# A change to a kernel

A Trainium2 kernel in Tile. Each change is traced through the code before it is run; then its result is given, and at the end why.

## The inputs

From the reference program:

~~~python
D_MODEL = 2048
BATCH = 1
SEQ = 512
DEPTH = 1
D_HGRN = D_MODEL // 2
HGRN_HEAD_DIM = 128
HGRN_HEADS = D_HGRN // HGRN_HEAD_DIM
D_CONV = D_MODEL - D_HGRN
D_MIX = D_HGRN + D_CONV
CONV_WIDTH = 3
CHUNK = 64
D_FF = -(-8 * D_MODEL // (3 * 256)) * 256
EPS = 1e-6
SPLIT_SIZES = (D_HGRN, D_HGRN, D_HGRN, D_HGRN, D_HGRN, D_CONV, D_CONV, D_CONV)
D_IN_PROJ = sum(SPLIT_SIZES)
SPLIT_OFFSETS = [int(o) for o in np.cumsum(SPLIT_SIZES)[:-1]]
kernel_name = "bidir_hgrn2_shortconv_hybrid"
_drawn_inputs = setup_inputs
def setup_inputs(seed: int = 0) -> dict:
    key = jax.random.key(seed)
    ks = jax.random.split(key, 12)
    f32 = jnp.float32
    nrm = lambda k, shape, fan_in: jax.random.normal(k, shape, f32) * (fan_in ** -0.5)
    return {
        "x": jax.random.normal(ks[0], (BATCH, SEQ, D_MODEL), f32),
        "attn_norm_w": 1.0 + 0.02 * jax.random.normal(ks[1], (DEPTH, D_MODEL), f32),
        "w_in": nrm(ks[2], (DEPTH, D_MODEL, D_IN_PROJ), D_MODEL),
        "lb_fwd": 0.1 * jax.random.normal(ks[3], (DEPTH, D_HGRN), f32),
        "lb_bwd": 0.1 * jax.random.normal(ks[4], (DEPTH, D_HGRN), f32),
        "hgrn_norm_w": 1.0 + 0.02 * jax.random.normal(ks[5], (DEPTH, D_HGRN), f32),
        "conv_w": nrm(ks[6], (DEPTH, CONV_WIDTH, D_CONV), CONV_WIDTH),
        "w_out": nrm(ks[7], (DEPTH, D_MIX, D_MODEL), D_MIX),
        "ffn_norm_w": 1.0 + 0.02 * jax.random.normal(ks[8], (DEPTH, D_MODEL), f32),
        "w_gate_up": nrm(ks[9], (DEPTH, D_MODEL, 2 * D_FF), D_MODEL),
        "w_down": nrm(ks[10], (DEPTH, D_FF, D_MODEL), D_FF),
        "final_norm_w": 1.0 + 0.02 * jax.random.normal(ks[11], (D_MODEL,), f32),
    }
def setup_inputs(seed=0):
    import zlib
    import numpy as np
    out = dict(_drawn_inputs(seed))
    spreads = {}
    factors = {'hgrn_norm_w': 7.588, 'ffn_norm_w': 4.744, 'final_norm_w': 2.903}
    for name, (base, spread) in spreads.items():
        noise = np.random.default_rng([zlib.crc32(name.encode()), seed]).standard_normal(out[name].shape)
        drawn = base * np.exp(spread * noise) if base else spread * noise
        out[name] = __import__('jax').numpy.asarray(drawn.astype(out[name].dtype))
    for name, factor in factors.items():
        out[name] = (out[name] * factor).astype(out[name].dtype)
    return out
~~~

## The kernel

This version passes the check below. Parts that the changes do not touch are left out, as marked.

~~~python
import math
from contextlib import ExitStack
import concourse.bass as bass
import concourse.tile as tile
from concourse import mybir
F32 = mybir.dt.float32
F32R = mybir.dt.float32r
I32 = mybir.dt.int32
AF = mybir.ActivationFunctionType
ALU = mybir.AluOpType
PSUM = bass.MemoryType.PSUM
DRAM = bass.MemoryType.DRAM
P = 128
T = 512
DM = 2048
KT = DM // P
NH = 8
NCV = 8
WORK = 2
CG = 3
DFF = 5632
FT = DFF // P
EPS = 1e-6
H = T // 2
QW = 8 * P
NJ = [8, 8, 6]
PDELAY, PRATE = 4, 4
PLAIN = [(), (1, 2, 4), (), ()]
RAWB, HLB = 4, 5
SPN, TPN, HPN = 39, 9, 19
C_ATT, C_LBF, C_LBB, C_HN, C_CV, C_FFN, C_FIN = 0, 16, 24, 32, 40, 64, 80
NSM = 96
def vap(t, off, dims):
    a = t[:]
    return bass.AP(a.tensor, a.offset + off, [list(a.ap[0])] + [list(d) for d in dims])
class K:
    def __init__(self, ctx, tc):
        self.tc, self.nc, self.ctx = tc, tc.nc, ctx
        self.n = 0
        self.const = self.pool(ctx, "const", 1)
        self.wp = self.pool(ctx, "wp", 3)
        self.dp = self.pool(ctx, "dp", 1, DRAM)
    def pool(self, ctx, name, bufs, space=None, **kw):
        if space is not None:
            kw["space"] = space
        return ctx.enter_context(self.tc.tile_pool(name=name, bufs=bufs, **kw))
    def nm(self, s):
        self.n += 1
        return f"{s}_{self.n}"
    def slot(self, dt=F32, pool=None):
        return (pool or self.tp).tile([P, T], dt, tag="s", name=self.nm("s"))
    def bank(self, tag):
        return self.ps.tile([P, T], F32, tag=tag, name=self.nm(tag), bufs=self.banks[tag])
    def constants(self, small):
        nc = self.nc
        c = self.const
        self.mhalf = c.tile([P, 4], F32, name="mhalf")
        nc.vector.memset(self.mhalf, -0.5)
        warm = c.tile([P, 4], F32, name="warm")
        nc.scalar.activation(warm, self.mhalf, AF.Sigmoid)
        self.sm = c.tile([P, NSM], F32, name="sm")
        nc.scalar.dma_start(out=self.sm, in_=small)
        self.ones = c.tile([P, P], F32, name="ones")
        nc.gpsimd.memset(self.ones, 1.0)
        self.ident = c.tile([P, P], F32, name="ident")
        self.block_diag(self.ident, 1)
    def block_diag(self, e, B):
        nc = self.nc
        n = P // B
        nc.gpsimd.affine_select(e, self.ones, [[-B, n], [0, B]], ALU.is_ge, 0.0, 0, 1)
        nc.gpsimd.affine_select(e, e, [[B, n], [0, B]], ALU.is_ge, 0.0, B - 1, -1)
    def rec_constants(self, pool):
# ... lines 73 to 75 left out
        for lb in range(7):
            if lb < 6:
                e = pool.tile([P, P], F32, tag="eq", name=f"eq{lb}", bufs=2)
# ... lines 79 to 81 left out
            m = pool.tile([P, P], I32, name=f"mask{lb}")
# ... lines 83 to 85 left out
        d = pool.tile([P, 16], F32, name="lb_d")
        lb = self.sm[:, C_LBF:C_LBF + 16]
        nc.vector.tensor_tensor(out=d, in0=lb, in1=lb, op=ALU.subtract)
        base = pool.tile([P, 16], F32, name="lb_base")
        nc.vector.memset(base, math.e)
        ex = pool.tile([P, 16], F32, name="lb_e")
        nc.gpsimd.tensor_tensor(out=ex, in0=base, in1=d, op=ALU.pow)
        rs = pool.tile([P, 16], F32, name="lb_r")
        nc.vector.reciprocal(out=rs, in_=ex)
        nc.vector.tensor_tensor(out=ex, in0=ex, in1=rs, op=ALU.mult)
        self.lb = pool.tile([P, 16], F32, name="lb")
        nc.vector.tensor_tensor(out=self.lb, in0=ex, in1=ex, op=ALU.subtract)
        self.omlb = pool.tile([P, 16], F32, name="omlb")
        nc.vector.tensor_scalar(out=self.omlb, in0=self.lb, scalar1=-1.0, scalar2=1.0,
                                op0=ALU.mult, op1=ALU.add)
    def sub(self, out, a, b):
        self.nc.vector.tensor_tensor(out=out, in0=a, in1=b, op=ALU.subtract)
    def add(self, out, a, b):
        self.nc.vector.tensor_tensor(out=out, in0=a, in1=b, op=ALU.add)
    def mul(self, out, a, b):
        self.nc.vector.tensor_tensor(out=out, in0=a, in1=b, op=ALU.mult)
    def split(self, hi, lo, src):
        self.nc.scalar.copy(hi, src)
        self.sub(lo, src, hi.bitcast(F32))
    def split_scaled(self, hi, lo, src, w):
        self.nc.scalar.activation(hi, src, AF.Copy, scale=w)
        self.nc.vector.scalar_tensor_tensor(out=lo, in0=src, scalar=w, in1=hi.bitcast(F32),
                                            op0=ALU.mult, op1=ALU.subtract)
    def hl(self, src, w=None, pool=None):
        pool = pool or self.sp
        hi, lo = self.slot(F32R, pool), self.slot(F32R, pool)
        if w is None:
            self.split(hi, lo, src)
        else:
            self.split_scaled(hi, lo, src, w)
        return hi, lo
    def load(self, dram, n=DM, pieces=1):
        raw = self.wp.tile([P, DM], F32, tag="raw", name=self.nm("raw"), bufs=RAWB)
        c = n // pieces
        for i in range(pieces):
            s = slice(i * c, (i + 1) * c)
            self.nc.sync.dma_start(out=raw[:, s], in_=dram[:, s])
        return raw
    def wsplit(self, src, n=QW, pieces=1):
        hi = self.wp.tile([P, QW], F32R, tag="hi", name=self.nm("hi"), bufs=HLB)
        lo = self.wp.tile([P, QW], F32R, tag="lo", name=self.nm("lo"), bufs=HLB)
        c = n // pieces
        for i in range(pieces):
            s = slice(i * c, (i + 1) * c)
            self.split(hi[:, s], lo[:, s], src[:, s])
        return hi, lo
    def weights(self, dram, n=DM, pieces=1):
        raw = self.load(dram, n, pieces)
        p = max(1, pieces * QW // n)
        return [self.wsplit(raw[:, c:min(c + QW, n)], min(QW, n - c), p) for c in range(0, n, QW)]
    def mm3(self, out, ahi, alo, bhi, blo, start, stop, **kw):
        mm = self.nc.tensor.matmul
        mm(out, ahi, bhi, start=start, stop=False, **kw)
        mm(out, ahi, blo, start=False, stop=False, **kw)
        mm(out, alo, bhi, start=False, stop=stop, **kw)
    def gemm(self, ws, act, tick=None):
        ps = self.bank("g")
        n = len(act)
        for i, (k, (ah, al)) in enumerate(act):
            hi, lo = ws[k // 8]
            s = slice((k % 8) * P, (k % 8 + 1) * P)
            self.mm3(ps, hi[:, s], lo[:, s], ah, al, i == 0, i == n - 1)
            if tick:
                tick()
        return ps
    def rstd_steps(self, sq, n, tn=T, plus=None, over=None, fill=lambda n: None):
        nc = self.nc
        g = tn // P
        ps = self.bank("m")
        for i in range(g):
            nc.tensor.matmul(ps[:, i:i + 1], sq[:, i * P:(i + 1) * P], self.ones[:, 0:1],
                             start=True, stop=True)
        yield from self.rstd_sums(ps, n, tn, plus, over, fill)
    def rstd_sums(self, ps, n, tn=T, plus=None, over=None, fill=lambda n: None):
        nc = self.nc
        g = tn // P
        ms = self.const.tile([P, 4], F32, tag="rs_ms", name=self.nm("ms"), bufs=2)
        fill(3)
        if plus is not None:
            self.add(ms, ps[:, :g], plus)
        nc.vector.tensor_scalar(out=ms[:, :g], in0=ps[:, :g] if plus is None else ms, scalar1=1.0 / n, scalar2=EPS,
                                op0=ALU.mult, op1=ALU.add)
        rc = self.const.tile([P, 4], F32, tag="rs_rc", name=self.nm("rc"), bufs=2)
        nc.gpsimd.tensor_tensor(out=rc[:, :g], in0=ms[:, :g], in1=self.mhalf[:, :g], op=ALU.pow)
        if over is not None:
            nc.vector.reciprocal(out=ms[:, :g], in_=over[:, :g])
            self.mul(rc[:, :g], rc[:, :g], ms[:, :g])
        fill(2)
        diag = self.slot()
        nc.vector.tensor_tensor(
            out=vap(diag, 0, [[P, g], [1, P]]), in0=vap(self.ident, 0, [[0, g], [1, P]]),
            in1=vap(rc, 0, [[1, g], [0, P]]), op=ALU.mult)
        yield
        pb = self.bank("m")
        nc.tensor.matmul(pb[:, :tn], self.ones, diag[:, :tn], start=True, stop=True)
        yield rc, pb
    def stationary(self, Kt, B):
        kc = self.slot()
        self.nc.scalar.copy(vap(kc, 0, [[2 * B, T // (2 * B)], [B, 2], [1, B]]),
                            vap(Kt, 0, [[2 * B, T // (2 * B)], [T + B, 2], [1, B]]))
        return kc
    def recurrence(self, q, Kt, T1, V, res):
        nc = self.nc
        rp = self.rp
        Qt = rp.tile([P, 2, T], F32, tag="Q", name=self.nm("Q"))
        self.mul(Qt[:, 0, :], q, T1[:, 1, :])
        self.mul(Qt[:, 1, :], q, T1[:, 0, :])
        A = rp.tile([P, 4, T], F32, tag="A", name=self.nm("A"))
        kd = self.slot()
        self.add(kd, Kt[:, 0, :], Kt[:, 1, :])
        self.mul(kd, kd, q)
        kc = self.stationary(Kt, 1)
        yield
        yield
        dc = self.bank("m")
        for g in range(4):
            nc.tensor.matmul(dc[:, g:g + 1], kd[:, g * P:(g + 1) * P], self.ones[:, 0:1],
                             start=True, stop=True)
        Ad = vap(A, 0, [[T + P, 4], [1, P]])
        self.mul(Ad, vap(self.ident, 0, [[0, 4], [1, P]]), vap(dc, 0, [[1, 4], [0, P]]))
        Tl, n = T1, T
        for lb in range(9):
            B = 1 << lb
# ... lines 214 to 226 left out
            else:
                for d in range(2):
                    ps = self.bank("r")
                    tq = 256 * (1 - d)
                    for j in range(2):
                        s = 2 * d + j
                        nc.tensor.matmul(ps[:, j * 256:(j + 1) * 256],
                                         Kt[:, d, s * P:(s + 1) * P],
                                         Qt[:, 1 - d, tq:tq + 256], start=True, stop=True)
                    nc.scalar.copy(A[:, 2 * d:2 * d + 2, tq:tq + 256],
                                   vap(ps, 0, [[256, 2], [1, 256]]))
                break
            np_ = T // (2 * B)
            kap = vap(Kt, 0, [[T + B, 2], [2 * B, np_], [1, B]])
            self.mul(kap, kap, vap(Tl, 1, [[n - 1, 2], [2, np_], [0, B]]))
            if 2 * B < P:
                kc = self.stationary(Kt, 2 * B)
            qb = vap(Qt, 0, [[2 * B, np_], [1, B]])
            self.mul(qb, qb, vap(Tl, n + 1, [[2, np_], [0, B]]))
            qf = vap(Qt, T + B, [[2 * B, np_], [1, B]])
            self.mul(qf, qf, vap(Tl, 0, [[2, np_], [0, B]]))
            if B < P:
                Tn = rp.tile([P, 2, n // 2], F32, tag=f"T{n // 2}", name=self.nm("T"))
                self.mul(Tn, vap(Tl, 0, [[n, 2], [2, n // 2]]), vap(Tl, 1, [[n, 2], [2, n // 2]]))
                Tl, n = Tn, n // 2
                nc.vector.copy_predicated(Ad, vap(self.masks[lb], 0, [[0, 4], [1, P]]),
                                          vap(ps, 0, [[P, 4], [1, P]]))
            else:
                nc.scalar.copy(vap(A, P, [[1280, 2], [384, 2], [1, P]]),
                               vap(ps, 0, [[256, 2], [128, 2], [1, P]]))
            yield
        yield
        po = self.bank("r")
        for s in range(4):
            nc.tensor.matmul(po, V[s], A[:, s, :], start=(s == 0), stop=(s == 3))
        res.append(po)
def body(tc, xT, small, wi, wp, wo, wg, wd, out):
    with ExitStack() as ctx:
        k = K(ctx, tc)
        k.constants(small)
        k.sp = k.pool(ctx, "sp", SPN)
        k.tp = k.pool(ctx, "tp", TPN)
        k.ps = k.pool(ctx, "ps", 1, PSUM)
        k.banks = {"g": 4, "r": 3, "m": 1}
        x1d = k.dp.tile([KT, P, T], F32, name="x1d")
        fd = k.dp.tile([4, 8, P, T], F32, name="fd")
        md = k.dp.tile([KT, P, T], F32, name="md")
        gd = k.dp.tile([NH, P, T], F32, name="gd")
        vd = k.dp.tile([8, P, 256], F32, name="vd")
        hfd = k.dp.tile([3, 8, 7, P, T], F32, name="hfd")
        E = mybir.EngineType
        by_hand = {E.PE, E.DVE, E.Activation}
        k.R = k.slot(pool=k.sp)
        k.rk = k.const.tile([P, 4], F32, name="rk")
        k.xsum = k.const.tile([P, 4], F32, name="xsum")
        k.ssum = k.slot(pool=k.sp)
        with ExitStack() as hctx:
            k.hp = k.pool(hctx, "hp0", HPN)
            with tc.manual_schedule(engines=by_hand):
                hT, F = start(k, xT, wi, vd)
                ws = stream(k, hT, F, xT, wp, gd, md)
        with tc.manual_schedule(engines={E.PE}):
            mhl = heads(k, ctx, hT, ws, wi, wp, gd, vd, md)
        forms, rho = out_proj(k, xT, mhl, wo, x1d, fd)
        with tc.manual_schedule(engines=by_hand):
            ffn(k, forms, fd, rho, wg, wd, hfd, x1d, out)
def start(k, xT, wi, vd):
    nc = k.nc
    col = lambda i: k.sm[:, i:i + 1]
    neg = k.const.tile([P, 8], F32, name="neg")
    nc.vector.tensor_scalar_mul(out=neg, in0=k.sm[:, C_ATT + 8:C_ATT + 16], scalar1=-1.0)
    hT, F = {}, {}
    order = [j + 4 * i for i in (0, 2, 1, 3) for j in range(4)]
    squares = []
    def columns():
        n, sq = squares.pop(0)
        for i in range(4):
            nc.tensor.matmul(sums[:, i:i + 1], sq[:, i * P:(i + 1) * P], k.ones[:, 0:1],
                             start=False, stop=n == KT - 1, skip_group_check=True)
    def forms(j, xa, xb):
        w = col(C_ATT + 8 + j)
        stt = nc.vector.scalar_tensor_tensor
        b11, b12, b21, b22 = xa[:, :H], xa[:, H:], xb[:, :H], xb[:, H:]
        nc.scalar.activation(xa, xa, AF.Copy, scale=col(C_ATT + j))
        yield
        k.sub(b11, b12, b11)
        stt(out=b12, in0=b22, scalar=w, in1=b12, op0=ALU.mult, op1=ALU.subtract)
        stt(out=b22, in0=b22, scalar=neg[:, j:j + 1], in1=b11, op0=ALU.mult, op1=ALU.add)
        stt(out=b21, in0=b21, scalar=w, in1=b22, op0=ALU.mult, op1=ALU.add)
        yield
        todo = []
        for i, (name, src) in enumerate((("t1", b11), ("t2", b22), ("t4", b21), ("t3", b12))):
            if name == "t3":
                hi, lo = [a[:, H:] for a in hT[j]]
            else:
                f = k.slot(F32R, k.sp if 3 * j + i < 5 else k.hp)
                hi, lo = f[:, :H], f[:, H:]
            nc.scalar.copy(hi, src)
            F[name, j] = hi, lo
            todo.append((lo, src, hi.bitcast(F32)))
        yield
        for t in todo:
            k.sub(*t)
    later = []
    def work(n):
        for _ in range(n):
            if later:
                if next(later[0], "end") == "end":
                    later.pop(0)
    raw = [[k.wp.tile([P, DM], F32, tag="raw", name=k.nm("raw"), bufs=RAWB) for _ in range(2)]
           for _ in range(2)]
    pss = [[k.bank(t) for t in "gggg"], [k.bank(t) for t in "rrrm"]]
    sums = pss[1][3][:, 256:]
    nc.vector.memset(sums[:, :4], 0.0)
    xs = {}
    for n, kt in enumerate(order):
        x = xs[kt] = k.slot(pool=k.hp if kt < 7 or 8 <= kt < 12 else None)
        nc.sync.dma_start(out=x, in_=xT[kt])
        if kt % 2 == 0:
            j = kt // 2
            s = slice((j % 4) * T, (j % 4 + 1) * T)
            d = slice((j % 2) * T, (j % 2 + 1) * T)
            for i in range(2):
                nc.sync.dma_start(out=raw[i][j // 4][:, s], in_=wi[i, j // 4, :, s])
        if kt % 4 == 0:
            w = [[k.wp.tile([P, QW], F32R, tag=t, name=k.nm(t), bufs=HLB) for t in ("hi", "lo")]
                 for _ in range(2)]
        hT[kt] = k.hl(x, col(C_ATT + kt))
        if kt % 2 == 0:
            for i in range(2):
                k.split(w[i][0][:, d], w[i][1][:, d], raw[i][j // 4][:, s])
        sq = k.slot()
        nc.scalar.activation(sq, x, AF.Square)
        squares.append((n, sq))
        work(WORK)
        e = slice((kt % 4) * 256, (kt % 4 + 1) * 256)
        for i in range(2):
            for t in range(4):
                s = slice(t * P, (t + 1) * P)
                k.mm3(pss[i][t][:, :256], hT[kt][0][:, s], hT[kt][1][:, s], w[i][0][:, e],
                      w[i][1][:, e], n == 0, n == KT - 1, skip_group_check=True)
        if n > 1:
            columns()
        if kt >= 8:
            later.append(forms(kt - 8, xs[kt - 8], xs[kt]))
    while squares:
        columns()
    nc.vector.tensor_copy(out=k.xsum, in_=sums[:, :4])
    for i in range(2):
        for t in range(4):
            if t % 2 == 0:
                v = k.slot()
            h = v[:, (t % 2) * 256:(t % 2 + 1) * 256]
            if t % 2:
                nc.vector.tensor_copy(out=h, in_=pss[i][t][:, :256])
            else:
                nc.scalar.copy(h, pss[i][t][:, :256])
            nc.sync.dma_start(out=vd[4 * i + t], in_=h)
    while later:
        work(1)
    for j in range(8):
        F["b11", j] = [a[:, :H] for a in hT[j]]
        F["b21", j] = [a[:, :H] for a in hT[j + 8]]
        F["b22", j] = [a[:, H:] for a in hT[j + 8]]
    return hT, F
def conv(k, j, u, y):
    w = [k.sm[:, C_CV + 3 * j + i:C_CV + 3 * j + i + 1] for i in range(3)]
    k.nc.vector.tensor_scalar_mul(out=y, in0=u, scalar1=w[1])
    for a, c, i in ((y[:, 1:], u[:, :T - 1], 0), (y[:, :T - 1], u[:, 1:], 2)):
        yield
        k.nc.vector.scalar_tensor_tensor(out=a, in0=c, scalar=w[i], in1=a, op0=ALU.mult, op1=ALU.add)
def stream(k, hT, F, xT, wp, gd, md):
    nc = k.nc
    L = HLB - 1
    later = []
    u, y = {}, {}
    first = []
    def gate(h, z):
        s = k.slot()
        nc.scalar.activation(s, z, AF.Sigmoid)
        yield
        k.mul(z, z, s)
        nc.sync.dma_start(out=gd[h], in_=z)
    def taps(j, h):
        k.mul(u[j], u[j], h)
        yield
        y[j] = h
        yield from conv(k, j, u.pop(j), h)
    def gated(j, b):
        m = y.pop(j)
        k.mul(m, m, b)
        nc.sync.dma_start(out=md[8 + j], in_=m)
        yield
        nc.scalar.activation(b, m, AF.Square)
        yield
        if first:
            k.add(k.ssum, k.ssum, b)
        else:
            nc.vector.tensor_copy(out=k.ssum, in_=b)
            first.append(j)
    make = []
    def unit(rows, done):
        make.append((lambda n=len(make): Proj(k, [wp[r] for r in rows], F, n > 1),
                     lambda unit, p: unit.post(p, done)))
    for c in range(CG):
        js = 2 * c, 2 * c + 1
        unit([33 + 3 * j for j in js], lambda i, z, js=js: u.update({js[i]: z}))
        unit([34 + 3 * j for j in js], lambda i, z, js=js: later.append(taps(js[i], z)))
        unit([32 + 3 * j for j in js], lambda i, z, js=js: later.append(gated(js[i], z)))
        for g in [(0,), (1,), (2, 3)][c]:
            unit([24 + 2 * g + i for i in range(2)],
                 lambda i, z, g=g: later.append(gate(2 * g + i, z)))
    s = Stream(k, make, [], len(make))
    rs = k.rstd_sums(k.xsum, DM)
    ws = []
    for i in s.run(L):
        if later:
            if next(later[0], "end") == "end":
                later.pop(0)
        if i == 0:
            next(rs)
        if i == 3:
            rc, pb = next(rs)
            nc.scalar.copy(k.R, pb)
            nc.vector.tensor_copy(out=k.rk, in_=rc)
        if i == len(s.steps) - 6:
            b12 = []
            for j in range(0, 8, 2):
                b12.append(k.slot())
                nc.sync.dma_start(out=vap(b12[-1], 0, [[H, 2], [1, H]]),
                                  in_=bass.AP(xT.tensor, xT.offset + j * P * T + H,
                                              [[T, P], [P * T, 2], [1, H]]))
        if i in (len(s.steps) - 4, len(s.steps) - 2):
            if not ws:
                raw = k.load(wp[0])
            c = len(ws) * QW
            ws.append(k.wsplit(raw[:, c:c + QW]))
    for j in range(8):
        k.split_scaled(hT[j][0][:, H:], hT[j][1][:, H:], b12[j // 2][:, (j % 2) * H:(j % 2 + 1) * H],
                       k.sm[:, C_ATT + j:C_ATT + j + 1])
    while later:
        if next(later[0], "end") == "end":
            later.pop(0)
    return ws
def heads(k, ctx, hT, w0, wi, wp, gd, vd, md):
    nc = k.nc
    rctx = ExitStack()
    k.rp = k.pool(rctx, "rp", 1, reuse_waits="tile")
    k.rec_constants(k.rp)
    col = lambda i: k.sm[:, i:i + 1]
    R, rk, ssum = k.R, k.rk, k.ssum
    act = [(kt, hT[kt]) for kt in [*range(8, KT), *range(8)]]
    pending = []
    count = []
    def tick():
        if pending and next(pending[0], "end") == "end":
            pending.pop(0)
    def segment():
        done, n = count
        count[0] += 1
        for _ in range(14 * (done + 1) // n - 14 * done // n):
            tick()
    def values_mm(w):
        two = [k.bank("g") for _ in range(2)]
        outs = [two[t // 2][:, (t % 2) * 256:(t % 2 + 1) * 256] for t in range(4)]
        for i, (kt, t) in enumerate((kt, t) for t in range(4) for kt in range(KT)):
            hi, lo = w[kt // 4]
            e = slice((kt % 4) * 256, (kt % 4 + 1) * 256)
            s = slice(t * P, (t + 1) * P)
            k.mm3(outs[t], hT[kt][0][:, s], hT[kt][1][:, s], hi[:, e], lo[:, e],
                  kt == 0, kt == KT - 1)
            if i % 2:
                segment()
        return outs
    def values(srcs):
        vs = []
        for t, src in enumerate(srcs):
            v = k.rp.tile([P, 256], F32, tag="v", name=k.nm("v"), bufs=8)
            nc.scalar.activation(v, src, AF.Copy, scale=rk[:, t:t + 1])
            vs.append(v)
        return vs
    def proj_mm(i):
        return k.gemm(w0 if i == 0 else k.weights(wp[i]), act, tick=segment)
    def evac(ps, pool=None):
        z = k.slot(pool=pool)
        k.mul(z, ps, R)
        return z
    def proj(i, pool=None):
        return evac(proj_mm(i), pool)
    mixed = {}
    mhl = []
    order = [*range(7), *range(8, 8 + 2 * CG), 7, *range(8 + 2 * CG, KT)]
    def again():
        i = order[len(mhl)]
        if i in mixed:
            m = mixed[i]
        else:
            m = k.slot()
            nc.sync.dma_start(out=m, in_=md[i])
        mhl.append((i, k.hl(m, pool=k.hp if len(mhl) < 9 else None)))
    def keep(i, m):
        sq = k.slot()
        nc.scalar.activation(sq, m, AF.Square)
        k.add(ssum, ssum, sq)
        if i in order[-2:]:
            mixed[i] = m
        else:
            nc.sync.dma_start(out=md[i], in_=m)
    def head_rest(h, q, Kt, T1, vs):
        res = []
        yield from k.recurrence(q, Kt, T1, vs, res)
        g = k.slot()
        nc.sync.dma_start(out=g, in_=gd[h])
        o = k.slot()
        nc.scalar.copy(o, res[0])
        sq = k.slot()
        nc.scalar.activation(sq, o, AF.Square)
        yield
        for r in k.rstd_steps(sq, P):
            if r is None:
                yield
        k.mul(o, o, r[1])
        nc.vector.scalar_tensor_tensor(out=o, in0=o, scalar=col(C_HN + h), in1=g,
                                       op0=ALU.mult, op1=ALU.mult)
        keep(h, o)
    V = {}
    def v(i):
        if i < 2:
            srcs = []
            for t in range(4):
                v = k.rp.tile([P, 256], F32, tag="v", name=k.nm("v"), bufs=8)
                nc.sync.dma_start(out=v, in_=vd[4 * i + t])
                srcs.append(v)
        else:
            srcs = values_mm([x for j in range(2) for x in k.weights(wi[i, j])])
        V[i] = values(srcs)
    Q, C = {}, {}
    def q(h):
        z = Q[h] = proj(3 * h, k.sp)
        s = k.slot()
        nc.scalar.activation(s, z, AF.Sigmoid)
        k.mul(z, z, s)
    def fb(h):
        z0 = proj(3 * h + 1)
        z1 = proj(3 * h + 2)
        while pending:
            tick()
        Kt = k.rp.tile([P, 2, T], F32, tag="K", name=k.nm("K"))
        T1 = k.rp.tile([P, 2, T], F32, tag="T512", name=k.nm("T1"))
        for d, z in enumerate((z0, z1)):
            c = d * 8 + h
            nc.scalar.activation(T1[:, d, :], z, AF.Sigmoid)
            nc.scalar.activation(Kt[:, d, :], z, AF.Sigmoid, scale=-1.0)
            nc.vector.tensor_scalar(out=T1[:, d, :], in0=T1[:, d, :],
                                    scalar1=k.omlb[:, c:c + 1], scalar2=k.lb[:, c:c + 1],
                                    op0=ALU.mult, op1=ALU.add)
            nc.vector.tensor_scalar_mul(out=Kt[:, d, :], in0=Kt[:, d, :],
                                        scalar1=k.omlb[:, c:c + 1])
        vs = [v[:, h % 2 * P:(h % 2 + 1) * P] for v in V[h // 2]]
        pending.append(head_rest(h, Q.pop(h), Kt, T1, vs))
    def c(i):
        j = i // 3 + 2 * CG
        C[i % 3] = proj(32 + 6 * CG + i, k.sp if i == 0 else None)
        if i % 3 == 2:
            b, u, hc = C[0], C[1], C[2]
            k.mul(u, u, hc)
            y = k.slot(pool=k.sp if j == NCV - 1 else None)
            for _ in conv(k, j, u, y):
                pass
            k.mul(y, y, b)
            keep(8 + j, y)
    size = {q: 16, v: 32, fb: 32, c: 16}
    windows = [[(v, 0), (v, 1), (q, 0), (fb, 0)],
               [(q, 1), (q, 2), (fb, 1)],
               [(q, 3), (q, 4), (fb, 2)],
               [(v, 2), (fb, 3)],
               [(q, 5), (q, 6), (fb, 4)],
               [(v, 3), (fb, 5)],
               [(q, 7), (fb, 6)],
               [(c, 0), (fb, 7)],
               [(c, 1), (c, 2), (c, 3)],
               [(c, 4), (c, 5)]]
    for n, window in enumerate(windows):
        count[:] = 0, sum(size[f] for f, i in window if f is not v or i > 1)
        for f, i in window:
            f(i)
        if n == 8:
            while pending:
                tick()
            rctx.close()
            k.hp = k.pool(ctx, "hp", HPN, reuse_waits="tile")
    while len(mhl) < KT:
        again()
    return mhl
def out_proj(k, xT, mhl, wo, x1d, fd):
    nc = k.nc
    F = {}
    spilled = ["t1", "t2", "b22", "t3"]
    def form(name, j, src):
        p = [p for p in FORMS if FORMS[p] == name][0]
        if p in PLAIN[0]:
            nc.sync.dma_start(out=fd[spilled.index(name), j, :, :H], in_=src)
            return
        f = k.slot(F32R, k.sp)
        k.split(f[:, :H], f[:, H:], src)
        if name in spilled:
            nc.sync.dma_start(out=fd[spilled.index(name), j], in_=f.bitcast(F32))
        else:
            F[name, j] = (f[:, :H], f[:, H:])
    steps = k.rstd_steps(k.ssum, DM, plus=k.xsum)
    next(steps)
    X = {}
    total = None
    for i in range(KT):
        j = i // 2
        e = j + 8 * (i % 2)
        ws = k.weights(wo[e])
        xs = k.slot()
        nc.sync.dma_start(out=xs, in_=xT[e])
        ps = k.gemm(ws, mhl)
        x1 = k.slot()
        k.add(x1, ps, xs)
        nc.sync.dma_start(out=x1d[e], in_=x1)
        if i == 0:
            total = k.slot()
            nc.scalar.activation(total, x1, AF.Square)
            rc, pb = next(steps)
            S = k.slot(pool=k.sp)
            nc.scalar.copy(S, pb)
        else:
            nc.scalar.activation(xs, x1, AF.Square)
            k.add(total, total, xs)
        x = k.slot()
        nc.vector.scalar_tensor_tensor(out=x, in0=x1, scalar=k.sm[:, C_FFN + e:C_FFN + e + 1],
                                       in1=S, op0=ALU.mult, op1=ALU.mult)
        X[i % 2] = x
        if i % 2:
            b11, b12 = X[0][:, :H], X[0][:, H:]
            b21, b22 = X[1][:, :H], X[1][:, H:]
            form("b11", j, b11)
            form("b21", j, b21)
            form("b22", j, b22)
            k.sub(b11, b12, b11)
            form("t1", j, b11)
            k.sub(b12, b22, b12)
            form("t3", j, b12)
            k.sub(b22, b11, b22)
            form("t2", j, b22)
            k.add(b21, b21, b22)
            form("t4", j, b21)
    return F, k.rstd_steps(total, DM, over=rc)
ORDER = (1, 2, 4, 5, 6, 3, 7)
FORMS = {1: "b11", 2: "b21", 4: "t4", 5: "t1", 6: "t2", 3: "b22", 7: "t3"}
class Unit:
    def __init__(self, k, rows, F, dma=False, nj=8):
        self.k, self.rows, self.F, self.dma, self.nj = k, rows, F, dma, nj
    def load(self, row):
        n = self.nj * P
        r = self.k.load(self.rows[row], 2 * n)
        if row == 0:
            self.a11, self.a12 = r[:, :n], r[:, n:2 * n]
        else:
            self.a21, self.a22 = r[:, :n], r[:, n:2 * n]
            if self.dma:
                self.sum(self.a21, self.a22)
    def sum(self, out, a):
        if self.dma:
            self.k.nc.gpsimd.dma_start(out=out, in_=a, accum_op=ALU.add)
        else:
            self.k.add(out, out, a)
    def sums(self, p):
        k = self.k
        if p == 4 and not self.dma:
            self.sum(self.a21, self.a22)
        if p == 5:
            k.sub(self.a11, self.a11, self.a21)
        if p == (5 if self.dma else 6):
            self.sum(self.a12, self.a11)
        if p == (5 if self.dma else 3):
            self.sum(self.a22, self.a11)
    def wsplit(self, p):
        k, n = self.k, self.nj * P
        self.sums(p)
        src = getattr(self, {1: "a11", 2: "a12", 4: "a22", 5: "a21", 6: "a11", 3: "a12", 7: "a22"}[p])
        hi = k.wp.tile([P, QW], F32R, tag="hi", name=k.nm("hi"), bufs=HLB)[:, :n]
        k.nc.scalar.copy(hi, src)
        yield
        lo = k.wp.tile([P, QW], F32R, tag="lo", name=k.nm("lo"), bufs=HLB)[:, :n]
        k.sub(lo, src, hi.bitcast(F32))
        yield hi, lo
# ... lines 717 to 723 left out
        ps = getattr(self, bank)
# ... lines 725 to 731 left out
        copy = k.nc.scalar.copy
# ... lines 733 to 748 left out
    def lower(self):
        k, s, v = self.k, self.s, self.v
        k.add(s[:, H:], v[:, H:], v[:, :H])
        k.add(s[:, :H], v[:, H:], self.e[:, :H])
        return s
class Proj(Unit):
    def post(self, p, done):
        super().post(p)
        k = self.k
        if p == 3:
            k.mul(self.g, self.g, k.R)
            done(0, self.g)
        elif p == 7:
            s = self.lower()
            k.mul(s, s, k.R)
            done(1, s)
class GateUp(Unit):
    def post(self, p, rho, done):
        super().post(p)
        k, g = self.k, self.g
        if p == 3:
            k.mul(g, g, rho)
            k.nc.scalar.activation(self.s, g, AF.Sigmoid)
        elif p == 7:
            k.mul(g, g, rho)
            k.mul(g, g, self.s)
            k.mul(g, g, self.lower())
            done(g)
class Down(Unit):
    def post(self, p, add0, add1):
        super().post(p)
        if p == 7:
            for out, t in ((add0, self.g), (add1, self.lower())):
                self.k.nc.gpsimd.dma_start(out=out, in_=t, accum_op=ALU.add)
# ... lines 783 to 785 left out
        copy = k.nc.scalar.copy
# ... lines 787 to 806 left out
class Final(Last):
    order = (1, 2, 4, 6, 7, 5, 3)
    def sums(self, p):
        k = self.k
        if p == 4:
            k.sub(self.a11, self.a11, self.a21)
        elif p == 6:
            self.sum(self.a12, self.a11)
            k.add(self.a22, self.a22, self.a11)
    def post(self, p, x, y, done):
        k = self.k
        copy = k.nc.scalar.copy
        lo, hi = slice(0, H), slice(H, T)
# ... lines 820 to 839 left out
class Stream:
    def __init__(self, k, make, zipped, last, begin=None):
        self.k, self.make, self.last, self.begin = k, make, last, begin
        self.units, self.splits, self.ws = {}, {}, {}
        steps = self.steps = []
# ... lines 845 to 857 left out
        for n in range(2):
            for row in range(2):
                self.load(n, row)
    def load(self, n, row):
        if row == 0:
            self.units[n] = self.make[n][0]()
        self.units[n].load(row)
    def wsplit(self, i):
        if 0 < i <= len(self.steps):
            n, p = self.steps[i - 1]
            self.ws[i - 1] = next(self.splits.pop(i - 1))
            if p in (3, 7) and n < len(self.make) - 2:
                self.load(n + 2, p // 7)
        if i < len(self.steps):
            n, p = self.steps[i]
            if self.begin:
                self.begin(n, p)
            self.splits[i] = self.units[n].wsplit(p)
            next(self.splits[i])
    def post(self, i):
        n, p = self.steps[i]
        self.make[n][1](self.units[n], p)
    def run(self, L):
        for i in range(L):
            self.wsplit(i)
        for i, (n, p) in enumerate(self.steps):
            self.wsplit(i + L)
            if i:
                self.post(i - 1)
            yield i
            self.units[n].product(p, self.ws.pop(i))
        self.post(i)
def ffn(k, F, fd, rsteps, wg, wd, hfd, x1d, out):
    nc = k.nc
    L = HLB - 1
    order = [16 * b + j + nj * i for b, nj in enumerate(NJ) for j in range(nj) for i in range(2)]
    later = []
    first = []
    rho = []
    def form(b, j, name, src, op=None, *ab):
        if op:
            op(src, *ab)
        i = list(FORMS.values()).index(name)
        if list(FORMS)[i] in PLAIN[1 + b]:
            nc.sync.dma_start(out=hfd[b, j, i, :, :H], in_=src)
            return
        f = k.slot(F32R)
        nc.scalar.copy(f[:, :H], src)
        yield
        k.sub(f[:, H:], src, f[:, :H].bitcast(F32))
        nc.sync.dma_start(out=hfd[b, j, i], in_=f.bitcast(F32))
    def forms(b, j, h0, h1):
        b11, b12, b21, b22 = h0[:, :H], h0[:, H:], h1[:, :H], h1[:, H:]
        before = None
        for args in (("b11", b11), ("b21", b21), ("b22", b22), ("t1", b11, k.sub, b12, b11),
                     ("t3", b12, k.sub, b22, b12), ("t2", b22, k.sub, b11, b22),
                     ("t4", b21, k.add, b21, b22)):
            now = form(b, j, *args)
            next(now, None)
            if before:
                next(before, None)
            before = now
            yield
        next(before, None)
    def done(n):
        def put(g):
            if n % 2 == 0:
                first.append(g)
            else:
                later.append(forms(n // 16, (n % 16) // 2, first.pop(), g))
        return put
    x, y = {}, {}
    sums = []
    def square(t, c):
        sq = k.slot()[:, c]
        nc.scalar.activation(sq, t[:, c], AF.Square)
        yield
        if sums:
            k.add(sums[0][:, c], sums[0][:, c], sq)
        else:
            sums.append(sq)
    def finish(c, end):
        rs = k.rstd_steps(sums[0][:, c], DM, H, fill=fill)
        next(rs)
        yield
        _, pb = next(rs)
        if not end:
            R = k.slot()[:, :H]
            nc.scalar.copy(R, pb[:, :H])
        yield
        for d in range(8):
            o = k.slot(pool=k.sp)
            for i in range(2):
# ... lines 951 to 960 left out
                yield
    def fill(n):
        for _ in range(n):
            if fin:
                next(fin[0], None)
    fin = []
    F = [F, {}, {}, {}]
# ... lines 968 to 970 left out
        make.append((lambda f=f, n=n: GateUp(k, (wg[f], wg[FT + f]), F[0], n > 3),
                     lambda u, p, n=n: u.post(p, rho[0] if rho else None, done(n))))
# ... lines 973 to 980 left out
        make.append((lambda d=d, kind=kind: kind(k, (wd[d, :, c], wd[d + 8, :, c]), F[3], d > 1, NJ[2]),
                     lambda u, p, d=d: u.post(p, x[d], y[d], lambda t, c: later.append(square(t, c)))))
    ends = [FT - 1, FT + 7, FT + 15]
    zipped = [0] + [n for e in ends for n in (e - 1, e + 1)] + [len(make) - 2]
    def begin(n, p):
        d = n - ends[2] - 1
        if d >= 0 and p == 1:
            y[d] = [k.slot(pool=k.hp if d < 3 else k.sp if d < 7 or e == d else None)
                    for e in (d, d + 8)]
            x[d] = [k.slot() for e in (d, d + 8)]
            for i in range(2):
                nc.sync.dma_start(out=x[d][i], in_=x1d[d + 8 * i])
    s = Stream(k, make, zipped, len(make) - 2, begin)
    steps = s.steps
    def work():
        if later:
            if next(later[0], "end") == "end":
                later.pop(0)
# ... lines 999 to 1001 left out
    def reload(phase, p, step):
        nj = 8 if phase == 0 else NJ[phase - 1]
        for j in range(nj):
            f = k.slot(F32R, pool=k.hp if p in (5, 6) or p == 3 and nj == 8 and j < HPN - 16 else k.sp)
            i = list(FORMS).index(p)
            src = fd[i - 3, j] if phase == 0 else hfd[phase - 1, j, i]
            if p in PLAIN[phase]:
                nc.sync.dma_start(out=f[:, H:].bitcast(F32), in_=src[:, :H])
                plain.append((step + PDELAY, f))
            else:
                nc.sync.dma_start(out=f.bitcast(F32), in_=src)
            F[phase][FORMS[p], j] = (f[:, :H], f[:, H:])
    def splits_due(i):
        while halves:
            f = halves.pop(0)
            k.sub(f[:, H:], f[:, H:].bitcast(F32), f[:, :H].bitcast(F32))
        while plain and plain[0][0] <= i and len(halves) < PRATE:
            f = plain.pop(0)[1]
            nc.scalar.copy(f[:, :H], f[:, H:].bitcast(F32))
            halves.append(f)
# ... lines 1022 to 1024 left out
    for i in s.run(L):
        n, p = steps[i]
        if i:
            while wait and wait[0][0] < i:
                reload(*wait.pop(0)[1:], i - 1)
        if not 0 <= i - quiet < 6:
            work()
# ... lines 1032 to 1046 left out
        if n in ends:
            wait.append((i + (2 if p in (5, 6, 3) else 0), ends.index(n) + 1, p))
    while later:
        work()
    end = finish(slice(H, T), True)
# ... lines 1052 to 1055 left out
    for _ in end:
        pass
    assert not wait
def layout(x, attn_norm_w, w_in, lb_fwd, lb_bwd, hgrn_norm_w, conv_w, w_out, ffn_norm_w,
           w_gate_up, w_down, final_norm_w):
# ... lines 1061 to 1071 left out
    wp = win[:, :, order, :].transpose(2, 1, 0, 3).reshape(56, P, DM)
    wi = w_in[:, 3072:4096].reshape(2, 8, P, 4, 256).transpose(3, 0, 2, 1, 4).reshape(4, 2, P, DM)
# ... lines 1074 to 1082 left out
def kernel(**inputs):
# ... lines 1084 to 1088 left out
    args = [nc.dram_tensor(n, a.shape, mybir.dt.from_np(a.dtype), kind="ExternalInput").ap()
            for n, a in arrays.items()]
    args.append(nc.dram_tensor("outT", (KT, P, T), F32, kind="ExternalOutput").ap())
# ... lines 1092 to 1097 left out
~~~

## The check

Each version is built for the chip and then run in the instruction-level simulator with its race detector on. The run must end, and the outputs must be finite and agree with the reference within bounds. A version can fail by a data race, a semaphore race, a deadlock, NaN or inf, wrong values, a read of memory that it has not written, or a refusal by the build. The simulator fills memory that was never written with NaN and refuses most reads of bytes that still belong to an earlier tile. Tile gives a tile its slot at its first write; tiles of one tag take their slots in the order in which the code first writes them, while other ready work may be reordered; a deadlock over slots is found when the kernel is built.

## Change 1, to the kernel above

~~~diff
--- before.py
+++ after.py
@@ -16,7 +16,7 @@
 KT = DM // P
 NH = 8
 NCV = 8
-WORK = 2
+WORK, WORK2 = 2, 1
 CG = 3
 DFF = 5632
 FT = DFF // P
@@ -153,19 +153,17 @@
             if tick:
                 tick()
         return ps
-    def rstd_steps(self, sq, n, tn=T, plus=None, over=None, fill=lambda n: None):
+    def rstd_steps(self, sq, n, tn=T, plus=None, keep=None, over=None, fill=lambda n: None):
         nc = self.nc
         g = tn // P
         ps = self.bank("m")
         for i in range(g):
             nc.tensor.matmul(ps[:, i:i + 1], sq[:, i * P:(i + 1) * P], self.ones[:, 0:1],
                              start=True, stop=True)
-        yield from self.rstd_sums(ps, n, tn, plus, over, fill)
-    def rstd_sums(self, ps, n, tn=T, plus=None, over=None, fill=lambda n: None):
-        nc = self.nc
-        g = tn // P
         ms = self.const.tile([P, 4], F32, tag="rs_ms", name=self.nm("ms"), bufs=2)
         fill(3)
+        if keep is not None:
+            nc.vector.tensor_copy(out=keep, in_=ps[:, :g])
         if plus is not None:
             self.add(ms, ps[:, :g], plus)
         nc.vector.tensor_scalar(out=ms[:, :g], in0=ps[:, :g] if plus is None else ms, scalar1=1.0 / n, scalar2=EPS,
@@ -272,6 +270,7 @@
         fd = k.dp.tile([4, 8, P, T], F32, name="fd")
         md = k.dp.tile([KT, P, T], F32, name="md")
         gd = k.dp.tile([NH, P, T], F32, name="gd")
+        zd = k.dp.tile([3, P, T], F32, name="zd")
         vd = k.dp.tile([8, P, 256], F32, name="vd")
         hfd = k.dp.tile([3, 8, 7, P, T], F32, name="hfd")
         E = mybir.EngineType
@@ -283,26 +282,20 @@
         with ExitStack() as hctx:
             k.hp = k.pool(hctx, "hp0", HPN)
             with tc.manual_schedule(engines=by_hand):
-                hT, F = start(k, xT, wi, vd)
-                ws = stream(k, hT, F, xT, wp, gd, md)
+                hT, F, later = start(k, xT, wi, wp, vd, zd)
+                ws = stream(k, hT, F, later, xT, wp, gd, md)
         with tc.manual_schedule(engines={E.PE}):
-            mhl = heads(k, ctx, hT, ws, wi, wp, gd, vd, md)
+            mhl = heads(k, ctx, hT, ws, wi, wp, gd, vd, zd, md)
         forms, rho = out_proj(k, xT, mhl, wo, x1d, fd)
         with tc.manual_schedule(engines=by_hand):
             ffn(k, forms, fd, rho, wg, wd, hfd, x1d, out)
-def start(k, xT, wi, vd):
+def start(k, xT, wi, wp, vd, zd):
     nc = k.nc
     col = lambda i: k.sm[:, i:i + 1]
     neg = k.const.tile([P, 8], F32, name="neg")
     nc.vector.tensor_scalar_mul(out=neg, in0=k.sm[:, C_ATT + 8:C_ATT + 16], scalar1=-1.0)
     hT, F = {}, {}
     order = [j + 4 * i for i in (0, 2, 1, 3) for j in range(4)]
-    squares = []
-    def columns():
-        n, sq = squares.pop(0)
-        for i in range(4):
-            nc.tensor.matmul(sums[:, i:i + 1], sq[:, i * P:(i + 1) * P], k.ones[:, 0:1],
-                             start=False, stop=n == KT - 1, skip_group_check=True)
     def forms(j, xa, xb):
         w = col(C_ATT + 8 + j)
         stt = nc.vector.scalar_tensor_tensor
@@ -310,20 +303,15 @@
         nc.scalar.activation(xa, xa, AF.Copy, scale=col(C_ATT + j))
         yield
         k.sub(b11, b12, b11)
-        stt(out=b12, in0=b22, scalar=w, in1=b12, op0=ALU.mult, op1=ALU.subtract)
         stt(out=b22, in0=b22, scalar=neg[:, j:j + 1], in1=b11, op0=ALU.mult, op1=ALU.add)
         stt(out=b21, in0=b21, scalar=w, in1=b22, op0=ALU.mult, op1=ALU.add)
         yield
         todo = []
-        for i, (name, src) in enumerate((("t1", b11), ("t2", b22), ("t4", b21), ("t3", b12))):
-            if name == "t3":
-                hi, lo = [a[:, H:] for a in hT[j]]
-            else:
-                f = k.slot(F32R, k.sp if 3 * j + i < 5 else k.hp)
-                hi, lo = f[:, :H], f[:, H:]
-            nc.scalar.copy(hi, src)
-            F[name, j] = hi, lo
-            todo.append((lo, src, hi.bitcast(F32)))
+        for i, (name, src) in enumerate((("t1", b11), ("t2", b22), ("t4", b21))):
+            f = k.slot(F32R, k.sp if 3 * j + i < 5 else k.hp)
+            nc.scalar.copy(f[:, :H], src)
+            F[name, j] = f[:, :H], f[:, H:]
+            todo.append((f[:, H:], src, f[:, :H].bitcast(F32)))
         yield
         for t in todo:
             k.sub(*t)
@@ -333,14 +321,16 @@
             if later:
                 if next(later[0], "end") == "end":
                     later.pop(0)
+    def total(n, sq):
+        if n:
+            k.add(k.ssum, k.ssum, sq)
+        yield
     raw = [[k.wp.tile([P, DM], F32, tag="raw", name=k.nm("raw"), bufs=RAWB) for _ in range(2)]
            for _ in range(2)]
     pss = [[k.bank(t) for t in "gggg"], [k.bank(t) for t in "rrrm"]]
-    sums = pss[1][3][:, 256:]
-    nc.vector.memset(sums[:, :4], 0.0)
     xs = {}
     for n, kt in enumerate(order):
-        x = xs[kt] = k.slot(pool=k.hp if kt < 7 or 8 <= kt < 12 else None)
+        x = xs[kt] = k.slot(pool=k.hp if kt % 8 < 6 else None)
         nc.sync.dma_start(out=x, in_=xT[kt])
         if kt % 2 == 0:
             j = kt // 2
@@ -355,23 +345,19 @@
         if kt % 2 == 0:
             for i in range(2):
                 k.split(w[i][0][:, d], w[i][1][:, d], raw[i][j // 4][:, s])
-        sq = k.slot()
+        sq = k.slot() if n else k.ssum
         nc.scalar.activation(sq, x, AF.Square)
-        squares.append((n, sq))
+        later.append(total(n, sq))
         work(WORK)
         e = slice((kt % 4) * 256, (kt % 4 + 1) * 256)
         for i in range(2):
             for t in range(4):
                 s = slice(t * P, (t + 1) * P)
                 k.mm3(pss[i][t][:, :256], hT[kt][0][:, s], hT[kt][1][:, s], w[i][0][:, e],
-                      w[i][1][:, e], n == 0, n == KT - 1, skip_group_check=True)
-        if n > 1:
-            columns()
+                      w[i][1][:, e], n == 0, n == KT - 1)
         if kt >= 8:
             later.append(forms(kt - 8, xs[kt - 8], xs[kt]))
-    while squares:
-        columns()
-    nc.vector.tensor_copy(out=k.xsum, in_=sums[:, :4])
+    ws = k.weights(wp[0])
     for i in range(2):
         for t in range(4):
             if t % 2 == 0:
@@ -382,23 +368,38 @@
             else:
                 nc.scalar.copy(h, pss[i][t][:, :256])
             nc.sync.dma_start(out=vd[4 * i + t], in_=h)
-    while later:
-        work(1)
+    act = [(kt, hT[kt]) for kt in range(KT)]
+    rs = k.rstd_steps(k.ssum, DM, keep=k.xsum)
+    for i in range(3):
+        ticks = [lambda: work(WORK2)] * KT
+        if i == 1:
+            ticks[3] = lambda: next(rs)
+            ticks[12] = lambda: rows(rs)
+        if i < 2:
+            ticks[13] = lambda: ws.extend(k.weights(wp[i + 1]))
+        def rows(rs):
+            rc, pb = next(rs)
+            nc.scalar.copy(k.R, pb)
+            nc.vector.tensor_copy(out=k.rk, in_=rc)
+        ps = k.gemm([ws.pop(0) for _ in range(2)], act, tick=lambda: ticks.pop(0)())
+        z = k.slot()
+        nc.scalar.copy(z, ps)
+        nc.sync.dma_start(out=zd[i], in_=z)
     for j in range(8):
         F["b11", j] = [a[:, :H] for a in hT[j]]
         F["b21", j] = [a[:, :H] for a in hT[j + 8]]
         F["b22", j] = [a[:, H:] for a in hT[j + 8]]
-    return hT, F
+        F["t3", j] = [a[:, H:] for a in hT[j]]
+    return hT, F, later
 def conv(k, j, u, y):
     w = [k.sm[:, C_CV + 3 * j + i:C_CV + 3 * j + i + 1] for i in range(3)]
     k.nc.vector.tensor_scalar_mul(out=y, in0=u, scalar1=w[1])
     for a, c, i in ((y[:, 1:], u[:, :T - 1], 0), (y[:, :T - 1], u[:, 1:], 2)):
         yield
         k.nc.vector.scalar_tensor_tensor(out=a, in0=c, scalar=w[i], in1=a, op0=ALU.mult, op1=ALU.add)
-def stream(k, hT, F, xT, wp, gd, md):
+def stream(k, hT, F, later, xT, wp, gd, md):
     nc = k.nc
     L = HLB - 1
-    later = []
     u, y = {}, {}
     first = []
     def gate(h, z):
@@ -424,6 +425,24 @@
         else:
             nc.vector.tensor_copy(out=k.ssum, in_=b)
             first.append(j)
+    def form(j):
+        x = b12[j // 2][:, (j % 2) * H:(j % 2 + 1) * H]
+        h, l = [a.bitcast(F32) for a in F["b22", j]]
+        nc.vector.scalar_tensor_tensor(out=x, in0=x, scalar=k.sm[:, C_ATT + j:C_ATT + j + 1], in1=h,
+                                       op0=ALU.mult, op1=ALU.subtract)
+        k.sub(x, l, x)
+        yield
+        hi, lo = F["t3", j]
+        nc.scalar.copy(hi, x)
+        yield
+        k.sub(lo, x, hi.bitcast(F32))
+    def load():
+        for j in range(0, 8, 2):
+            x = k.slot()
+            nc.sync.dma_start(out=vap(x, 0, [[H, 2], [1, H]]),
+                              in_=bass.AP(xT.tensor, xT.offset + j * P * T + H,
+                                          [[T, P], [P * T, 2], [1, H]]))
+            yield x
     make = []
     def unit(rows, done):
         make.append((lambda n=len(make): Proj(k, [wp[r] for r in rows], F, n > 1),
@@ -437,28 +456,25 @@
             unit([24 + 2 * g + i for i in range(2)],
                  lambda i, z, g=g: later.append(gate(2 * g + i, z)))
     s = Stream(k, make, [], len(make))
-    rs = k.rstd_sums(k.xsum, DM)
+    b12 = list(load())
+    t3 = [form(j) for j in range(8)]
     ws = []
     for i in s.run(L):
+        if i == 0:
+            while later:
+                if next(later[0], "end") == "end":
+                    later.pop(0)
+        for j in range(8):
+            if max(0, j - 1) <= i:
+                next(t3[j], None)
         if later:
             if next(later[0], "end") == "end":
                 later.pop(0)
-        if i == 0:
-            next(rs)
-        if i == 3:
-            rc, pb = next(rs)
-            nc.scalar.copy(k.R, pb)
-            nc.vector.tensor_copy(out=k.rk, in_=rc)
-        if i == len(s.steps) - 6:
-            b12 = []
-            for j in range(0, 8, 2):
-                b12.append(k.slot())
-                nc.sync.dma_start(out=vap(b12[-1], 0, [[H, 2], [1, H]]),
-                                  in_=bass.AP(xT.tensor, xT.offset + j * P * T + H,
-                                              [[T, P], [P * T, 2], [1, H]]))
+        if i == len(s.steps) - 8:
+            b12 = list(load())
         if i in (len(s.steps) - 4, len(s.steps) - 2):
             if not ws:
-                raw = k.load(wp[0])
+                raw = k.load(wp[3])
             c = len(ws) * QW
             ws.append(k.wsplit(raw[:, c:c + QW]))
     for j in range(8):
@@ -468,7 +484,7 @@
         if next(later[0], "end") == "end":
             later.pop(0)
     return ws
-def heads(k, ctx, hT, w0, wi, wp, gd, vd, md):
+def heads(k, ctx, hT, w0, wi, wp, gd, vd, zd, md):
     nc = k.nc
     rctx = ExitStack()
     k.rp = k.pool(rctx, "rp", 1, reuse_waits="tile")
@@ -506,12 +522,17 @@
             vs.append(v)
         return vs
     def proj_mm(i):
-        return k.gemm(w0 if i == 0 else k.weights(wp[i]), act, tick=segment)
+        return k.gemm(w0 if i == 3 else k.weights(wp[i]), act, tick=segment)
     def evac(ps, pool=None):
         z = k.slot(pool=pool)
         k.mul(z, ps, R)
         return z
     def proj(i, pool=None):
+        if i < 3:
+            z = k.slot(pool=pool)
+            nc.sync.dma_start(out=z, in_=zd[i])
+            k.mul(z, z, R)
+            return z
         return evac(proj_mm(i), pool)
     mixed = {}
     mhl = []
@@ -607,7 +628,7 @@
                [(c, 1), (c, 2), (c, 3)],
                [(c, 4), (c, 5)]]
     for n, window in enumerate(windows):
-        count[:] = 0, sum(size[f] for f, i in window if f is not v or i > 1)
+        count[:] = 0, sum(size[f] for f, i in window if (f, i) not in windows[0])
         for f, i in window:
             f(i)
         if n == 8:
~~~

### Trace

1. The hunks, in order.
 - Constants: `WORK, WORK2 = 2, 1`.
 - `rstd_steps` absorbs `rstd_sums` and gains `keep`, a copy of `ps[:, :g]` to SBUF.
 - `body`: new DRAM tile `zd` [3, P, T]; `later` is passed from `start` to `stream`.
 - `start`, squares: `columns()` and its PSUM columns in the "m" bank go. Each square is added into `k.ssum` by `total(n, sq)`, queued in `later`.
 - `start`, forms: three forms instead of four; `x` goes to `hp` for `kt % 8 < 6`, otherwise to `tp`.
 - `start`, tail: three plain gemms on `wp[0..2]` go to `zd`; `rs` runs from their ticks; the draining `while later` goes.
 - `stream`: `form(j)` builds t3 over `hT[j][:, H:]`; four `b12` slots are loaded early and again at `len - 8`.
 - `heads`: `proj(i < 3)` reads `zd`; `w0` belongs to i == 3; `count` changes.

2. `rstd_steps`. `keep` is `k.xsum` [P, 4] and `ps[:, :4]` is fp32 PSUM, one PSUM input on VectorE, which is legal. Other callers pass `plus`, `over` and `fill` by keyword, so the new parameter's position shifts nothing. `k.xsum` is written there before `out_proj` reads it through `plus`. This closes.

3. Weight slots. The `hi` tag has 5 slots. The main loop takes pairs 0 to 7, `wp[0]` takes 8 and 9, `wp[1]` takes 10 and 11 (reusing 5 and 6), and `wp[2]` takes 12 and 13 (reusing 7 and 8). Each reused pair's matmuls are issued before the new split. `stream` begins at 14, reusing 9, after all three gemms. No cycle here. `raw` for `wp[0]` reuses a slot whose splits are already issued.

4. `hp`, 19 slots. The x tiles there are kt 0..5 and 8..13, twelve in all. Forms use 24 slots, 5 in `sp` (2 + 32 + 5 = 39, exactly SPN) and 19 in `hp`. By the end of the main loop only forms 0..3 could have run, adding 7 in `hp`: 12 + 7 = 19 even with nothing freed. The later 12 replace x tiles as their forms finish. This fits.

5. `tp`, 9 slots: how fast does `later` drain? One `work` call is one `next`, and popping costs its own call. `total` runs its add on the first `next`, yields, and ends on the second: 2 calls. `forms` has three yields: 4 calls. `work(WORK)` gives 2 calls per trip, exactly what the trip's own `total` consumes. Any `forms` in the queue therefore makes a backlog.

6. By hand, with Tn a total and Fj a form; `total` is appended before `work`, `forms` after the matmuls.
 - n = 0..4: each Tn finishes. After n = 4 (kt = 8) F0 is queued.
 - n = 5: queue F0, T5; F0 takes two steps. Append F1.
 - n = 6: F0 ends. Append F2. n = 7: T5 runs. Append F3.
 - n = 8, 9: F1 takes its four steps.
 - n = 10: T6 runs. n = 11, 12: F2. Append F4 after n = 12.
 - n = 13: T7 runs. n = 14, 15: F3.
 - Left after the loop: T8 to T12, F4, T13, F5, T14, F6, T15, F7.

7. Live `tp` tiles from this table. n = 0 uses `k.ssum`; every later `sq` is in `tp`. Of the x tiles, kt 6, 7, 14 and 15 are there, at n = 10, 11, 14 and 15.
 - Before n = 10: sq6 to sq9, 4 live.
 - n = 10: x6 and sq10 make 6; T6 frees one: 5.
 - n = 11: x7 and sq11: 7. n = 12: sq12: 8.
 - n = 13: sq13: 9, full; T7 then frees sq7: 8.
 - n = 14: x14 makes 9 (sq8 to sq13, x6, x7, x14). Then `nc.scalar.activation(sq, x, AF.Square)` needs a tenth slot.

8. Can one of the nine be freed before sq14 is written? x6 and x7 are read by F6 and F7, x14 by F6, all far back in the queue. sq8 to sq13 are released by the adds T8 to T13 on VectorE; the earliest is T8. VectorE and ScalarE are both in `by_hand`, so their written order stands. Between sq14 and T8 stands F3, whose first step is `nc.scalar.activation(xa, xa, AF.Copy, scale=...)` on ScalarE, behind sq14. F3's `k.sub(b11, b12, b11)` on VectorE waits for that activation, and T8 is behind that `k.sub`. The `lo` subtraction for n = 15 is also ahead of T8 and needs ScalarE's `hi` copy, again behind sq14. The cycle is closed: sq14 needs a slot from T8, T8 follows VectorE work that needs ScalarE work after sq14. It does not depend on DMA timing.

9. Was the old count near the limit too? There the x tiles in `tp` were kt 7, 12, 13, 14 and 15, five, and a square was consumed by `columns()` on PE with a lag of two trips, so about three were live: 8 of 9. The old code fits and the new one does not, which agrees with the constant.

10. The norm sums, taken apart from the slots. Is `k.ssum` complete at `next(rs)`, gemm 1, tick 3? Gemm 0 gives 15 calls (tick 13 loads weights) and gemm 1 gives 3, so 18. They cover T8 to T12 (10), F4 (4), T13 (2) and two steps of F5. T14 and T15 are not added. The four matmuls would then sum 14 of 16 row tiles, leaving R roughly 7 percent high and `k.xsum` short. Tile orders reads after writes already issued, not after later ones. This is a second, independent fault, of finite values.

11. Remaining places. t3: `x = w*x - h`, then `l - x` gives b22 - b12, the same form as before. Its in-place write to `hT[j][:, H:]` follows the gemms that read it. `form(7)` takes its first step at i = 6 and its last at i = 8; the step order and `product` are partly left out, so whether p = 7 of unit 0 comes earlier is not decided here. `zd[i]` is written before `heads` reads it, and R multiplies it there, matching `evac`. In `heads`, window 0 holds every i < 3 except `q(1)` = wp[3], which uses `w0` at i == 3, consistent.

12. Weighing: the slot cycle at n = 14 holds on every schedule that keeps ScalarE and VectorE in written order, and it is met at build time, before any value exists. The incomplete norm sum would give wrong values only if the build got past it. The forecast is a deadlock over the nine `tp` slots.

Verdict before the run: it deadlocks (chance of passing: 3 in 100).

### Result

The version deadlocked.

~~~text
DeadlockException: Deadlock detected!
Tile s_98_676 (needed by I-677, InstActivation from kernel.py::349) is waiting for a slot of tag 's' of pool 'tp' (bufs=9); all of that tag's slots are held by s_64_434, s_68_470, s_72_505, s_75_517, s_76_544, s_79_550, s_87_596, s_94_637, s_95_664.
Tile raw_149_1031 (needed by I-1032, InstDMACopy from kernel.py::127) is waiting for a slot of tag 'raw' of pool 'wp' (bufs=4); all of that tag's slots are held by raw_106_747, raw_119_835, raw_137_944, raw_148_1029.
If the tiles on a line above must be live at the same time, raise bufs= for their tag or give some of them another tag.
  line 1113, in kernel: with tile.TileContext(nc) as tc:
~~~

## Trying a fix

Steps 7 and 8 found it: `s_98_676` is sq14, and the nine `tp` holders are sq8 to sq13, x6, x7 and x14. The `raw` line is fallout. Adding each square in its own trip also cures step 10; faster `form(j)` steps cover step 11's open t3 timing.

~~~diff
--- before.py
+++ after.py
@@ -322,8 +322,4 @@
                 if next(later[0], "end") == "end":
                     later.pop(0)
-    def total(n, sq):
-        if n:
-            k.add(k.ssum, k.ssum, sq)
-        yield
     raw = [[k.wp.tile([P, DM], F32, tag="raw", name=k.nm("raw"), bufs=RAWB) for _ in range(2)]
            for _ in range(2)]
@@ -348,5 +344,6 @@
         sq = k.slot() if n else k.ssum
         nc.scalar.activation(sq, x, AF.Square)
-        later.append(total(n, sq))
+        if n:
+            k.add(k.ssum, k.ssum, sq)
         work(WORK)
         e = slice((kt % 4) * 256, (kt % 4 + 1) * 256)
@@ -466,5 +463,5 @@
                     later.pop(0)
         for j in range(8):
-            if max(0, j - 1) <= i:
+            if max(0, j - 4) <= i:
                 next(t3[j], None)
         if later:
~~~

Each square frees its slot in its trip, so `tp` holds at most four x tiles and one square there. After the loop F5 owes two calls and F6 and F7 four each: ten, within gemm 0's fifteen. `hp` peaks within 19, and `k.ssum` is complete before `next(rs)`. With `j - 4`, `form(7)` ends at i = 5. The open risk is `tp` in `stream`, where four `b12` slots meet the partly left-out unit tiles. Chance of passing: 77 in 100.

The patched version passed the check.

The pass confirms that direct adds end the wait over `tp`, so the patch cures the deadlock; it was not run on a chip. It gives up queueing the adds: each now stands on VectorE right behind its square. A separate queue for the totals, drained in every trip, should also do, but no run tried it. The `j - 4` line rests on a guess at the left-out step order, so its need is not proven.

## Why change 1 failed

The check's statement on slots and the `by_hand` order decide it: a pool tile whose last read waits in a queue holds its slot until that read, and on an engine kept in written order a read written behind work that waits for the blocked write, through data or through an engine's written order, can never free it while every other slot of the tag is held in the same way. Before the change the squares stood outside `later`: `columns()` read them on the PE two trips behind. The sum has its own rule: all adds must be written before its matmuls.

On a chip. The build stops while the instructions are being ordered, so no program exists and nothing reaches a chip.

The trace in hindsight. Steps 5 to 8 decided it, and their recount holds. Step 9's old count also holds: five x tiles plus three squares.

Step 11 is false in "window 0 holds every i < 3 except `q(1)` = wp[3]". Window 0 uses indices 0, 1 and 2, all of them; `q(1)` is index 3 and lies in window 1.

Step 10's second fault recounts correctly: 15 + 3 = 18 calls, with T14 and T15 missing at the first `next(rs)`. Its effect was not run. The patched version does not have it, since all fifteen adds are written before any gemm tick. On step 11's open t3 timing: the patched version also moved the steps of `form(j)` earlier, so its pass does not show whether `j - 1` was late.

To carry over. When a change moves the last read of a pool tile into a shared work queue, run the queue trip by trip and count the tiles still unread against `bufs`. Check too that the queue has drained up to every item that a later sum needs.
